# A change to a kernel

A Trainium2 kernel in Tile. Each change is traced through the code before it is run; then its result is given, and at the end why.

## The reference

~~~python
import math
import jax, jax.numpy as jnp
from jax import lax
import numpy as np
D_MODEL = 1024
BATCH = 1
SEQ = 2048
DEPTH = 1
N_MEM = 256
D_MIX = D_MODEL
RET_WIDTH = D_MIX // 2
RET_HEADS = 4
RET_HEAD_DIM = RET_WIDTH // RET_HEADS
POOL_WIDTH = D_MIX - RET_WIDTH
POOL_WINDOWS = (2, 4, 8, 16)
POOL_GROUP = POOL_WIDTH // len(POOL_WINDOWS)
IN_COLS = 4 * RET_WIDTH + POOL_WIDTH
CHUNK = 128
ROPE_BASE = 10000.0
XA_HEADS = 4
XA_HEAD_DIM = D_MODEL // XA_HEADS
D_FF = ((8 * D_MODEL // 3 + 255) // 256) * 256
CONV_WIDTH = 3
EPS = 1e-6
kernel_name = "hybrid_retention_pool_trunk"
def rmsnorm(x, g):
    x32 = x.astype(jnp.float32)
    y = x32 * lax.rsqrt(jnp.mean(x32 * x32, axis=-1, keepdims=True) + EPS)
    return (y * g.astype(jnp.float32)).astype(x.dtype)
def rope(t, positions):
    dh = t.shape[-1]
    inv_freq = jnp.exp(-math.log(ROPE_BASE) * jnp.arange(0, dh, 2, dtype=jnp.float32) / dh)
    ang = positions.astype(jnp.float32)[..., None] * inv_freq
    cos = jnp.cos(ang)[:, :, None, :].astype(t.dtype)
    sin = jnp.sin(ang)[:, :, None, :].astype(t.dtype)
    t1, t2 = jnp.split(t, 2, axis=-1)
    return jnp.concatenate([t1 * cos - t2 * sin, t2 * cos + t1 * sin], axis=-1)
def retention(q, k, v, positions):
    B, S, _ = q.shape
    H, Dh = RET_HEADS, RET_HEAD_DIM
    dt = q.dtype
    N = S // CHUNK
    q = rope(q.reshape(B, S, H, Dh), positions)
    k = rope(k.reshape(B, S, H, Dh), positions) * (Dh ** -0.5)
    v = v.reshape(B, S, H, Dh)
    def to_chunks(t):
        return t.reshape(B, N, CHUNK, H, Dh).transpose(0, 3, 1, 2, 4)
    qc, kc, vc = to_chunks(q), to_chunks(k), to_chunks(v)
    lg = jnp.log1p(-jnp.exp2(-5.0 - jnp.arange(H, dtype=jnp.float32)))
    idx = jnp.arange(CHUNK, dtype=jnp.float32)
    diff = idx[:, None] - idx[None, :]
    dmat = jnp.where(diff >= 0, jnp.exp(lg[:, None, None] * jnp.maximum(diff, 0.0)), 0.0).astype(dt)
    zeta = jnp.exp(lg[:, None] * (CHUNK - 1 - idx)).astype(dt)
    xi = jnp.exp(lg[:, None] * (idx + 1.0)).astype(dt)
    chunk_decay = jnp.exp(lg * CHUNK).astype(dt)
    scores = jnp.einsum('bhnid,bhnjd->bhnij', qc, kc) * dmat[:, None]
    intra = jnp.einsum('bhnij,bhnjv->bhniv', scores, vc)
    kv = jnp.einsum('bhnjd,bhnjv->nbhdv', kc * zeta[:, None, :, None], vc)
    def step(state, kv_n):
        return state * chunk_decay[None, :, None, None] + kv_n, state
    _, states_before = lax.scan(step, jnp.zeros((B, H, Dh, Dh), dt), kv)
    cross = jnp.einsum('bhnid,nbhdv->bhniv', qc, states_before) * xi[:, None, :, None]
    return (intra + cross).transpose(0, 2, 3, 1, 4).reshape(B, S, H, Dh)
def head_rmsnorm(y, g):
    B, S, H, Dh = y.shape
    y32 = y.astype(jnp.float32)
    y32 = y32 * lax.rsqrt(jnp.mean(y32 * y32, axis=-1, keepdims=True) + EPS)
    return (y32.reshape(B, S, H * Dh) * g.astype(jnp.float32)).astype(y.dtype)
def pool_mixer(u, w, scale):
    B, S, _ = u.shape
    u32 = u.astype(jnp.float32)
    cs = jnp.cumsum(u32, axis=1)
    t1 = jnp.arange(1, S + 1, dtype=jnp.int32)
    groups = []
    for gi, wlen in enumerate(POOL_WINDOWS):
        c = cs[:, :, gi * POOL_GROUP:(gi + 1) * POOL_GROUP]
        lower = jnp.concatenate([jnp.zeros((B, wlen, POOL_GROUP), jnp.float32), c[:, :S - wlen]], axis=1)
        count = jnp.minimum(t1, wlen).astype(jnp.float32)[None, :, None]
        mean = (c - lower) / count
        groups.append(mean - u32[:, :, gi * POOL_GROUP:(gi + 1) * POOL_GROUP])
    pooled = jnp.stack(groups, axis=2).astype(u.dtype)
    out = jnp.einsum('bsgc,gcd->bsgd', pooled, w).reshape(B, S, POOL_WIDTH)
    return out * scale
def cross_attn(h, mem_n, wq, wkv, wo):
    B, S, _ = h.shape
    q = (h @ wq).reshape(B, S, XA_HEADS, XA_HEAD_DIM)
    k, v = jnp.split(mem_n @ wkv, 2, axis=-1)
    k = k.reshape(B, N_MEM, XA_HEADS, XA_HEAD_DIM)
    v = v.reshape(B, N_MEM, XA_HEADS, XA_HEAD_DIM)
    s = jnp.einsum('bshd,bmhd->bhsm', q, k).astype(jnp.float32) * (XA_HEAD_DIM ** -0.5)
    p = jax.nn.softmax(s, axis=-1).astype(v.dtype)
    o = jnp.einsum('bhsm,bmhd->bshd', p, v).reshape(B, S, D_MODEL)
    return o @ wo
def conv_glu_ffn(h, w_up, conv_w, conv_b, w_down):
    a = h @ w_up
    S = a.shape[1]
    a1 = jnp.pad(a, ((0, 0), (1, 0), (0, 0)))[:, :S]
    a2 = jnp.pad(a, ((0, 0), (2, 0), (0, 0)))[:, :S]
    c = conv_w[0] * a2 + conv_w[1] * a1 + conv_w[2] * a + conv_b
    gate, val = jnp.split(c, 2, axis=-1)
    return (jax.nn.silu(gate) * val) @ w_down
def setup_inputs(seed: int = 0) -> dict:
    key = jax.random.key(seed)
    ks = jax.random.split(key, 24)
    def nrm(k, shape, scale):
        return jax.random.normal(k, shape, jnp.float32) * scale
    L = DEPTH
    x = nrm(ks[0], (BATCH, SEQ, D_MODEL), 1.0)
    mem = nrm(ks[1], (BATCH, N_MEM, D_MODEL), 1.0)
    offs = jax.random.randint(ks[2], (BATCH, 1), 0, 1024, dtype=jnp.int32)
    positions = (offs + jnp.arange(SEQ, dtype=jnp.int32)[None, :]).astype(jnp.int32)
    return {
        "x": x,
        "mem": mem,
        "positions": positions,
        "mix_norm_g": 1.0 + nrm(ks[3], (L, D_MODEL), 0.02),
        "w_in": nrm(ks[4], (L, D_MODEL, IN_COLS), D_MODEL ** -0.5),
        "ret_gn_g": 1.0 + nrm(ks[5], (L, RET_WIDTH), 0.02),
        "pool_w": nrm(ks[6], (L, len(POOL_WINDOWS), POOL_GROUP, POOL_GROUP), POOL_GROUP ** -0.5),
        "pool_scale": 0.5 + nrm(ks[7], (L, POOL_WIDTH), 0.1),
        "w_out": nrm(ks[8], (L, D_MIX, D_MODEL), (2.0 * D_MIX) ** -0.5),
        "xa_norm_g": 1.0 + nrm(ks[9], (L, D_MODEL), 0.02),
        "mem_norm_g": 1.0 + nrm(ks[10], (D_MODEL,), 0.02),
        "xa_wq": nrm(ks[11], (L, D_MODEL, D_MODEL), D_MODEL ** -0.5),
        "xa_wkv": nrm(ks[12], (L, D_MODEL, 2 * D_MODEL), D_MODEL ** -0.5),
        "xa_wo": nrm(ks[13], (L, D_MODEL, D_MODEL), (2.0 * D_MODEL) ** -0.5),
        "ffn_norm_g": 1.0 + nrm(ks[14], (L, D_MODEL), 0.02),
        "ffn_w_up": nrm(ks[15], (L, D_MODEL, 2 * D_FF), D_MODEL ** -0.5),
        "ffn_conv_w": nrm(ks[16], (L, CONV_WIDTH, 2 * D_FF), CONV_WIDTH ** -0.5),
        "ffn_conv_b": nrm(ks[17], (L, 2 * D_FF), 0.01),
        "ffn_w_down": nrm(ks[18], (L, D_FF, D_MODEL), (2.0 * D_FF) ** -0.5),
        "final_norm_g": 1.0 + nrm(ks[19], (D_MODEL,), 0.02),
    }
def reference(x, mem, positions, mix_norm_g, w_in, ret_gn_g, pool_w, pool_scale, w_out,
              xa_norm_g, mem_norm_g, xa_wq, xa_wkv, xa_wo, ffn_norm_g, ffn_w_up,
              ffn_conv_w, ffn_conv_b, ffn_w_down, final_norm_g):
    mem_n = rmsnorm(mem, mem_norm_g)
    R = RET_WIDTH
    for l in range(DEPTH):
        h = rmsnorm(x, mix_norm_g[l])
        proj = h @ w_in[l]
        q, k, v, g, u = jnp.split(proj, [R, 2 * R, 3 * R, 4 * R], axis=-1)
        y_ret = jax.nn.silu(g) * head_rmsnorm(retention(q, k, v, positions), ret_gn_g[l])
        y_pool = pool_mixer(u, pool_w[l], pool_scale[l])
        x = x + jnp.concatenate([y_ret, y_pool], axis=-1) @ w_out[l]
        x = x + cross_attn(rmsnorm(x, xa_norm_g[l]), mem_n, xa_wq[l], xa_wkv[l], xa_wo[l])
        x = x + conv_glu_ffn(rmsnorm(x, ffn_norm_g[l]), ffn_w_up[l], ffn_conv_w[l],
                             ffn_conv_b[l], ffn_w_down[l])
    return rmsnorm(x, final_norm_g)
_drawn_inputs = setup_inputs
def setup_inputs(seed=0):
    import zlib
    import numpy as np
    out = dict(_drawn_inputs(seed))
    spreads = {}
    factors = {'mix_norm_g': 4.544,
     'ret_gn_g': 8.0,
     'xa_norm_g': 8.0,
     'mem_norm_g': 8.0,
     'ffn_norm_g': 15.086,
     'ffn_conv_b': 30.091,
     'final_norm_g': 8.057}
    for name, (base, spread) in spreads.items():
        noise = np.random.default_rng([zlib.crc32(name.encode()), seed]).standard_normal(out[name].shape)
        drawn = base * np.exp(spread * noise) if base else spread * noise
        out[name] = __import__('jax').numpy.asarray(drawn.astype(out[name].dtype))
    for name, factor in factors.items():
        out[name] = (out[name] * factor).astype(out[name].dtype)
    return out
~~~

## The kernel

This version passes the check below. Parts that the changes do not touch are left out, as marked.

~~~python
import bisect
import collections
import math
import random
from contextlib import ExitStack
import concourse.bass as bass
import concourse.tile as tile
from concourse import mybir
from concourse._compat import with_exitstack
F32 = mybir.dt.float32
F32R = mybir.dt.float32r
F16 = mybir.dt.float16
# ... lines 13 to 17 left out
P = 128
D = 1024
KT = D // P
SEQ = 2048
NMEM = 256
T = 1024
SUB = 512
NB = SEQ // T
# ... lines 26 to 34 left out
TOP, TOP4 = 15, 13
# ... lines 36 to 49 left out
class Arena:
    def __init__(self, width):
        self.width, self.at, self.freed, self.clock, self.low = width, [], {}, 1, 1 << 30
        self.tiles = []
    def add(self, t, slots):
        self.tiles.append(t)
        for i in range(slots):
            self.freed[len(self.at)] = 0
            self.at.append((len(self.tiles) - 1, i))
# ... lines 59 to 63 left out
    def take(self, n=1, far=False):
        far = len(self.tiles) - 1 if far or n >= 8 else 0
        best = None
        for i in self.freed:
            w, c = self.at[i]
            if n == 1 or (n == 2 and i + 1 in self.freed and self.at[i + 1][0] == w) or (c % n == 0 and self.whole(i, n)):
                split = w > 0 and (n < 8 and self.whole(i, 8)) + (n < 4 and self.whole(i, 4))
                key = (w != far, split, max(self.freed[i + j] for j in range(n)), i)
                if best is None or key < best:
                    best = key
        assert best is not None, f"no room for {n} of {len(self.freed)}"
        i = best[-1]
        for j in range(n):
            del self.freed[i + j]
        self.low = min(self.low, len(self.freed))
        return Region(self, i, n)
class Region:
    def __init__(self, arena, first, n):
        self.arena, self.first, self.n = arena, first, n
        t, c = arena.at[first]
# ... lines 84 to 86 left out
        self.h = self.r.bitcast(F16) if t.dtype == F32 else None
    def pair(self, j=0, w=SUB):
        at = 2 * SUB * j
        return self.h[:, at : at + w], self.h[:, at + w : at + 2 * w]
    def free(self):
        for j in range(self.n):
            assert self.first + j not in self.arena.freed
            self.arena.freed[self.first + j] = self.arena.clock
            self.arena.clock += 1
# ... lines 96 to 109 stand in the diff
        n *= c
    return n
class Operand:
    def __init__(self, a, rings):
        b = a.bass_ap
        t = b.tensor
        self.name, self.dtype = t.name, str(b.dtype).split(".")[-1]
        self.ap = [(int(s), int(c)) for s, c in b.ap]
        self.off, self.n = int(b.offset), _count(self.ap)
        self.dram_row = rings["dram"].get(t.name)
        self.dram = self.dram_row is not None or type(t).__name__ != "Tile"
# ... lines 121 to 125 left out
    def keys(self):
# ... lines 127 to 129 left out
        if self.dram:
# ... lines 131 to 140 left out
        at = [self.off % self.row]
# ... lines 142 to 180 left out
        self.before, self.behind = {}, {}
# ... lines 182 to 208 left out
    lines, at = collections.defaultdict(Times), {}
# ... lines 210 to 221 left out
        at[v] = t
    return at
def ordered(tc, rings):
    nodes, last, readers = [], {}, collections.defaultdict(list)
    users, turns = collections.defaultdict(list), collections.defaultdict(list)
    for ins in tc.nc.cur_bb.bb.instructions:
# ... lines 228 to 231 left out
        for a in v.reads + v.outs:
            if a.ring is not None and a.name not in users:
                tag, bufs = a.ring
                turns[tag].append(a.name)
# ... lines 236 to 241 left out
            users[a.name].append(v)
# ... lines 243 to 247 left out
        for k in rk:
            readers[k].append(v)
# ... lines 250 to 255 left out
        nodes.append(v)
# ... lines 257 to 274 left out
    def moved(seed, rank, at):
        rnd = random.Random(seed)
        line = sorted((at[v], v.step) for v in nodes if v.engine == "PE")
        gaps = [(b, b - a - w) for (a, w), (b, _) in zip(line, line[1:]) if b - a - w > 50]
        mid = rnd.choices([g for g, _ in gaps], [w for _, w in gaps])[0] + rnd.uniform(-0.8, 0.2) * SPAN
# ... lines 280 to 284 left out
    rank, at = again(forwards(latest))
    for seed in MOVES:
        rank, at = moved(seed, rank, at)
    before = {}
# ... lines 289 to 296 left out
        before[v.engine] = v
@with_exitstack
def trunk(ctx, tc, xT, memT, pos, w_qkgu, w_v, wkv, wqT, wo, wout_r, wout_p, poolT, w_up, w_dn, vecs, consts, outT):
    nc = tc.nc
    pe, act, dve, pool, sp = nc.tensor, nc.scalar, nc.vector, nc.gpsimd, nc.sync
# ... lines 302 to 309 left out
    S = Arena(SUB)
# ... lines 311 to 314 left out
    sp.dma_start(vc, vecs)
# ... lines 316 to 320 left out
    mixg, xag, memg, ffng, fing = (vec(KT) for _ in range(5))
    pscale, gng = vec(4), vec(4)
    cw_at = o
    cw = [vec(2 * NF) for _ in range(3)]
# ... lines 325 to 331 left out
    dmat = [cst(P) for _ in range(HEADS)]
# ... lines 333 to 336 left out
    turns = {"dram": {}}
    def dram(name, shape):
        t = drp.tile(shape, F32, tag=name, name=name)
        turns["dram"][t.name] = math.prod(shape[shape.index(P) + 1 :])
        return t
# ... lines 342 to 349 left out
        dve.memset(more[:, 0:1], 0.0)
        S.add(more, 2 * n)
    X1d = dram("X1d", [NB, KT, P, T])
    X2d = dram("X2d", [NB, KT, P, T])
    Yd = dram("Yd", [KT, P, T])
    Gd = dram("Gd", [NB, NF, P, T])
    Md = dram("Md", [2, KT, P, SUB])
    VWd = dram("VWd", [KT, P, KT, P])
    rope_d = dram("rope_d", [NB, 3, P, SUB])
# ... lines 359 to 364 stand in the diff
    WDd = dram("WDd", [3, KT // 2, 7, P, SUB])
    state = tile_of("state", [P, HEADS, P])
    halo = tile_of("halo", [P, EARLY + LATE, 2, 2])
    phalo = tile_of("phalo", [P, 4, 16])
    ones = tile_of("ones", [P, P])
    ones16 = tile_of("ones16", [P, P], BF16)
    sq = tile_of("sq", [P, 320])
    sq_at = [0]
    scl_t = tile_of("scl_t", [P, 400])
# ... lines 374 to 381 left out
    def counts(n=1):
        sq_at[0] += n
        assert sq_at[0] <= 320
        return sq[:, sq_at[0] - n : sq_at[0]]
    rings = {"mm": [0, 1, 2, 3], "aux": [4, 5, 6], "side": [7]}
    def bank(kind):
        i = rings[kind].pop(0)
        rings[kind].append(i)
        return ring(psp.tile([P, SUB], F32, tag=f"bank{i}", name=nm(kind)), f"bank{i}", 1)
    SUM_ENG, SQ_ENG = dve, dve
    def mmps():
        return bank("mm")
# ... lines 394 to 405 left out
    def stt(out, a, s, b, op0=ALU.mult, op1=ALU.add):
        dve.scalar_tensor_tensor(out=out, in0=a, scalar=s, in1=b, op0=op0, op1=op1)
    def bcast(v, n):
        return v.rearrange("p (a o) -> p a o", o=1).to_broadcast([P, v.shape[1], n])
    def squared(src, col):
        junk = S.take()
        act.activation(junk.f[:, : src.shape[-1]], src, AF.Square, accum_out=col)
        junk.free()
    def power(cols, top):
        s, inv = column(), column()
        e, b = small(1), ring(smp.tile([P, 1], BF16, tag="sb", name=nm("sb"), bufs=4), "sb", 4)
        if cols.shape[1] > 1:
            with nc.allow_low_precision("a bound within one part in 256"):
                dve.reduce_sum(out=b, in_=cols, axis=AX.X)
        else:
            dve.tensor_copy(b, cols)
        ps = bank("side")[:, :1]
        pe.matmul(ps, ones16, b, start=True, stop=True)
        ts(dve, e.bitcast(I32), ps.bitcast(I32), 24, ALU.logical_shift_right)
        ts(dve, s.bitcast(I32), e.bitcast(I32), -float(1 << 23), ALU.mult, float((189 + top) << 23), ALU.add)
        ts(dve, inv.bitcast(I32), e.bitcast(I32), float(1 << 23), ALU.mult, float((65 - top) << 23), ALU.add)
        return s, inv
    def high(src, hi, scale=None):
        if scale is None:
            act.activation(hi, src, AF.Copy)
        else:
            act.activation(hi, src, AF.Identity, scale=scale)
    def low(src, hi, lo, scale=None):
        if scale is None:
            tt(dve, lo, src, hi, ALU.subtract)
        else:
            stt(lo, src, scale, hi, ALU.mult, ALU.subtract)
    def cut(src, pr, scale=None):
        high(src, pr[0], scale)
        low(src, *pr, scale)
    def passes(ps, lhs, rhs, start, stop, more=False):
        (lh, ll), (rh, rl) = lhs, rhs
        pe.matmul(ps, lh, rh, start=start, stop=False, skip_group_check=more)
        pe.matmul(ps, lh, rl, start=False, stop=False, skip_group_check=more)
        pe.matmul(ps, ll, rh, start=False, stop=stop, skip_group_check=more)
    def load(src, far=False):
        r = S.take(far=far)
        sp.dma_start(r.f[:, : src.shape[-1]], src)
        return r
    def rsqrt(y, v):
        t = small(v.shape[1])
        ts(dve, y.bitcast(I32), v.bitcast(I32), -0.5, ALU.mult, 1597463007.0, ALU.add)
        for _ in range(3):
            tt(dve, t, y, y, ALU.mult)
            stt(t, t, -0.5, v, ALU.mult, ALU.mult)
            stt(y, t, 1.5, y, ALU.add, ALU.mult)
    def stats(sums, kind="side"):
        cols = [ap[:, t * P : (t + 1) * P] for ap in sums for t in range(ap.shape[1] // P)]
        n = len(cols)
        ps = bank(kind)
        for t, ap in enumerate(cols):
# ... lines 462 to 473 left out
        ps = bank(kind)[:, :n]
# ... lines 475 to 477 left out
    def tokens_norm(acc, out, scale=1.0):
        y = stats([r.f for r in acc])
        for r in acc:
# ... lines 481 to 486 left out
        for s in range(NS):
            ps = spread(ds[s])
            r = S.take()
            act.activation(r.f, ps, AF.Copy, scale=scale)
            out.append(r)
            yield
    def squares(n, src, acc, eng):
        if n == 0:
            act.activation(acc, src, AF.Square)
        else:
            q = S.take()
            act.activation(q.f, src, AF.Square)
            tt(eng, acc, acc, q.f, ALU.add)
            q.free()
    behind, sides = [iter(())], []
    def finish():
        for _ in behind[0]:
            pass
    def beside(gen, rate=1.0, after=0):
        sides.append([gen, rate, -after * rate])
    def drain(gen=None):
        for s in list(sides):
            if gen is None or s[0] is gen:
                for _ in s[0]:
                    pass
                sides.remove(s)
# ... lines 513 to 521 left out
    scales = {}
    waiting, loaded, ready = [], [], []
    def begin():
        key, srcs, top = waiting.pop(0)
        raw = [load(src) for src in srcs]
# ... lines 527 to 532 left out
    def fetch():
        if not loaded:
            begin()
        key, raw, c, top = loaded.pop(0)
        if c is not None:
            scales[key] = power(c, top)
        up, inv = scales[key]
# ... lines 540 to 544 left out
    def want(key, srcs, top=TOP):
        waiting.append((key, srcs, top))
# ... lines 547 to 552 left out
    def unit(key, rhs, evac, extra=None, ahead=1, order=range(4)):
        while not ready:
            fetch()
        k0, hs, inv = ready.pop(0)
# ... lines 557 to 561 left out
        if extra is not None:
            both = column()
            tt(dve, both, inv, extra, ALU.mult)
            inv = both
        ps = [mmps() for _ in range(NS)]
# ... lines 567 to 582 left out
    def folded_weights():
# ... lines 584 to 595 left out
        raws, first = [], []
        for h in range(2):
            raws.append(S.take(2))
            sp.dma_start(raws[h].f.rearrange("p (k m) -> p k m", m=NMEM), memT.rearrange("(k p) m -> p k m", p=P)[:, 4 * h : 4 * h + 4])
            if h == 0:
                first = [load(flat(wkv[0])[:, i * SUB : (i + 1) * SUB]) for i in range(2)]
        sp.dma_start(cs_t, consts)
        for h in range(2):
# ... lines 604 to 609 left out
            if h == 0:
# ... lines 611 to 616 left out
                first = hs
# ... lines 618 to 637 left out
        def project(n, hs=None):
            hs = hs or pairs_of(flat(wkv[n]))
            ps = mmps()[:, :NMEM]
            for k in range(KT):
                w = [hs[k // 4].r[:, i * SUB + (k % 4) * P : i * SUB + (k % 4 + 1) * P] for i in range(2)]
                passes(ps, w, (mh[:, k], ml[:, k]), k == 0, k == KT - 1)
# ... lines 644 to 646 left out
        def row_pairs(src):
            u = FD.take(2)
            for i in range(2):
                r = load(src[:, i * SUB : (i + 1) * SUB])
# ... lines 651 to 653 left out
        def keep(dst, t, n):
            sp.dma_start(dst, t.f.rearrange("p (n c) -> p n c", n=n))
# ... lines 656 to 660 left out
        begun = [project(0, first)]
        norm = memory_norm()
        next(norm)
        begun.append(project(1))
        next(norm)
        begun.append(project(2))
# ... lines 667 to 685 left out
        for h in range(HEADS):
            dp = [row_pairs(wqT[(2 * h + dt) * P : (2 * h + dt + 1) * P, :]) for dt in range(2)]
            for k2 in range(KT // 2):
                ps = bank("side")
                for j in range(2):
                    for dt in range(2):
                        k = 2 * k2 + j
                        w = [dp[dt].r[:, i * T + k * P : i * T + (k + 1) * P] for i in range(2)]
                        passes(ps[:, j * NMEM : (j + 1) * NMEM], w, (kp4[:, 2 * h + dt, 0], kp4[:, 2 * h + dt, 1]), dt == 0, dt == 1)
                t = S.take()
                for j in range(2):
                    k = 2 * k2 + j
                    act.activation(t.f[:, j * NMEM : (j + 1) * NMEM], ps[:, j * NMEM : (j + 1) * NMEM], AF.Identity, scale=xag[:, k : k + 1])
                squared(t.f, mq[:, 4 * h + k2 : 4 * h + k2 + 1])
                keep(Md[h // 2, 2 * k2 : 2 * k2 + 2, :, (h % 2) * NMEM : (h % 2 + 1) * NMEM].rearrange("k p m -> p k m"), t, 2)
# ... lines 701 to 704 left out
            if h == HEADS - 1:
                kk.free()
                scales["M"] = power(mq, TOP4)
            yield
        for h in range(HEADS):
            dp = [row_pairs(wo[(2 * h + dt) * P : (2 * h + dt + 1) * P, :]) for dt in range(2)]
            for mt in range(2):
                for nh in range(2):
                    ps = bank("side")
                    for dt in range(2):
                        lh = [vp4[:, 2 * h + dt, i, mt * P : (mt + 1) * P] for i in range(2)]
                        w = [dp[dt].r[:, i * T + nh * SUB : i * T + (nh + 1) * SUB] for i in range(2)]
                        passes(ps, lh, w, dt == 0, dt == 1)
                    t, at = S.take(), 4 * h + 2 * mt + nh
                    if nh:
                        act.activation(t.f, ps, AF.Identity, scale=rn[:, mt : mt + 1])
                    else:
                        ts(dve, t.f, ps, rn[:, mt : mt + 1], ALU.mult)
                    squared(t.f, vwq[:, at : at + 1])
                    keep(tiles4(VWd, nh, 2 * h + mt), t, 4)
# ... lines 725 to 728 left out
            if h == HEADS - 1:
                vv.free()
                got = power(vwq, TOP4)
                ts(dve, got[1], got[1], 2.0**-PROB, ALU.mult)
                for j in range(KT // 2):
                    scales["vw", j] = got
# ... lines 735 to 737 left out
        sp.dma_start(r3, poolT.rearrange("g p c -> p g c"))
# ... lines 739 to 742 left out
        for g in range(4):
            u = row_pairs(wout_p[g])
            for nh in range(2):
                ps = bank("side")
                lh = [pw.r[:, i * SUB + g * P : i * SUB + (g + 1) * P] for i in range(2)]
                passes(ps, lh, [u.r[:, i * T + nh * SUB : i * T + (nh + 1) * SUB] for i in range(2)], True, True)
                t = S.take()
                act.activation(t.f, ps, AF.Copy)
                keep(tiles4(WPd, nh, g), t, 4)
# ... lines 752 to 755 left out
    gains = {}
    def gain(name, g, top):
        c = counts()
        junk = S.take()
        act.activation(junk.f[:, :KT], g, AF.Square, accum_out=c)
        junk.free()
        s, inv = power(c, top - 5)
        out = column(KT)
        ts(dve, out, g, s, ALU.mult)
# ... lines 765 to 776 stand in the diff
                    keep[k, s] = x
                yield
        yield from tokens_norm(acc, rb)
        fours = [{} for _ in range(4)]
        for i in range(2 * KT):
            j, h, s = (i % 8 // 2, i // 8, i % 2) if keep else (i // 4, i // 2 % 2, i % 2)
# ... lines 783 to 792 stand in the diff
        for r in rb:
            r.free()
        if keep is not None:
            rest.append(fours)
    def sums_of(four, j, xc):
        return seven(four, keeper(xc, j, far=True), (1, 2, 4, 6))
    def x_sums(rest, xc):
        for fours in rest:
            for j in range(4):
                yield from sums_of(fours[j], j, xc)
        rest.clear()
    def rope_tables(b):
# ... lines 805 to 807 left out
        for s in range(NS):
            at = b * T + s * SUB
            sp.dma_start(pi[64 * s : 64 * s + 64], pos[0:1, at : at + SUB].to_broadcast([64, SUB]))
        A, B1, B2, S_, N_ = (S.take() for _ in range(5))
# ... lines 812 to 827 left out
        stt(sm, b1, r20[0] * 2.0**-20, b3)
        stt(sm, b2, r8[0] * 2.0**-8, sm)
# ... lines 830 to 835 left out
        stt(sm, n, -tau[0], sm)
        for i in (1, 2):
            yield
            stt(a, b1, r20[i] * 2.0**-20, a)
            stt(a, b2, r8[i] * 2.0**-8, a)
            stt(a, n, -tau[i], a)
# ... lines 842 to 845 left out
        for i in range(3):
            stt(sm, n, -tau[i], sm)
# ... lines 848 to 852 left out
        act.activation(b1, sm, AF.Sin, scale=-1.0)
        stt(n, sm, -1.0, sm, ALU.mult, ALU.max)
        act.activation(sm, n, AF.Sin, bias=half_pi, scale=-1.0)
        N_.free()
        for i, r in enumerate((S_, B1, B2)):
            sp.dma_start(rope_d[b, i], r.f)
            r.free()
        yield
    def rope_block(b):
        out = []
        for s in range(NS):
            rows = slice(64 * s, 64 * s + 64)
            c, n = S.take(), S.take()
            for hf in range(2):
                to = slice(64 * hf, 64 * hf + 64)
                sp.dma_start(c.f[to], rope_d[b, 0][rows])
                sp.dma_start(n.f[to], rope_d[b, 1 + hf][rows])
# ... lines 870 to 903 stand in the diff
            gs[g][s] = e or S.take()
            act.activation(gs[g][s].f, src, AF.Silu, scale=iv)
        return take
    def heads_of(b, qk, cs):
        def take(g, s, src, e, iv):
            finish()
            if not cs:
                cs.extend(rope_block(b))
            c, sn = cs[s]
            t, d = S.take(), e or S.take()
            for lo in (0, 64):
                to, at = slice(lo, lo + 64), slice(64 - lo, 128 - lo)
                act.activation(t.f[to], src[at], AF.Identity, scale=iv[at])
            tt(dve, t.f, t.f, sn.f, ALU.mult)
            stt(d.f, src, iv, c.f, ALU.mult, ALU.mult)
            tt(dve, d.f, d.f, t.f, ALU.add)
            t.free()
            qk[g][s] = d
        return take
    def retention(b, h, qkg, v, mix, col):
        q, k, gs = qkg
        st = state[:, h]
        def part(ap, c):
            return ap[:, c * P : (c + 1) * P]
        def four(ap):
            return ap.rearrange("p (c i) -> p c i", c=4)
        class Half:
            def __init__(self, s):
                self.s = s
# ... lines 933 to 939 stand in the diff
                    pe.matmul(part(sc, c), self.ch(k, c), self.ch(q, c), start=True, stop=True)
                for c in range(4):
                    pe.transpose(part(kt, c), self.ch(k, c), ident)
                self.pr, self.kn = S.take(), S.take()
                dm = dmat[h].rearrange("p (o i) -> p o i", o=1).to_broadcast([P, 4, P])
                tt(dve, four(self.pr.f), four(sc), dm, ALU.mult)
                act.activation(self.kn.f, kt, AF.Identity, scale=zeta[:, h : h + 1])
            def states(self):
                self.kv = aux()
                for c in range(4):
                    pe.matmul(part(self.kv, c), part(self.kn.f, c), self.vch(c), start=True, stop=True)
                self.cur = [None if b == 0 and self.s == 0 else st]
                for c in range(3):
                    nxt = part(self.kn.f, c)
                    if self.cur[c] is None:
                        dve.tensor_copy(nxt, part(self.kv, c))
                    else:
                        stt(nxt, self.cur[c], decay[h], part(self.kv, c))
                    self.cur.append(nxt)
            def values(self):
                y = aux()
                for c in range(4):
                    pe.matmul(part(y, c), part(self.pr.f, c), self.vch(c), start=True, stop=self.cur[c] is None)
                    if self.cur[c] is not None:
                        pe.matmul(part(y, c), self.ch(q, c), self.cur[c], start=False, stop=True)
                stt(st, self.cur[3], decay[h], part(self.kv, 3))
                for c in range(4):
                    act.activation(part(self.pr.f, c), part(y, c), AF.Square, accum_out=ss[:, 4 * self.s + c : 4 * self.s + c + 1])
                act.activation(self.kn.f, y, AF.Copy)
            def mixed(self):
                mt = aux()
                for c in range(4):
                    act.activation(part(self.kn.f, c), part(self.kn.f, c), AF.Identity, scale=ss[:, 4 * self.s + c : 4 * self.s + c + 1])
                for c in range(4):
                    pe.transpose(part(mt, c), part(self.kn.f, c), ident)
                t = mix[h, self.s] = self.pr
                stt(t.f, mt, gng[:, h : h + 1], gs[self.s].f, ALU.mult, ALU.mult)
                squared(t.f, col[:, 2 * h + self.s : 2 * h + self.s + 1])
# ... lines 978 to 985 left out
        a.values()
# ... lines 987 to 990 left out
        c.values()
# ... lines 992 to 1000 left out
    def pools_of(b, groups, mix, col):
        held = {}
        def take(i, s, src, e, iv):
            u = S.take(2)
            act.activation(u.f[:, 16 : 16 + SUB], src, AF.Identity, scale=iv)
            if e is not None:
                e.free()
            held[i, s] = u
            if (i, 0) in held and (i, 1) in held:
                for s in range(NS):
                    pooled(groups[i], s, held[i, s])
            elif s == 0:
                pooled(groups[i], s, u)
                held.pop((i, s))
                held[i, 0] = None
        def pooled(g, s, u):
# ... lines 1017 to 1019 left out
            bufs = [S.take(2) for _ in range(2 if g else 1)]
# ... lines 1021 to 1036 left out
            else:
                stt(out.f, d, 1.0 / w, cur, ALU.mult, ALU.subtract)
            squared(out.f, col[:, 8 + 2 * g + s : 8 + 2 * g + s + 1])
# ... lines 1040 to 1042 left out
    def mix_tokens(mix, col, scale, xc, far):
        scale.append(power(col, TOP4))
        yield
        for j in range(4):
            yield from seven({(h, s): mix[j + 4 * h, s] for h in range(2) for s in range(NS)}, keeper(xc, j, scale[0][0], far))
    def attention_tokens(b, xc):
        rb = []
        yield from tokens_norm(acc1[b], rb, float(1 << NORMED))
        for j in range(4):
            four = {}
            for h in range(2):
                for s in range(NS):
                    d = four[h, s] = load(X1d[b, j + 4 * h][:, s * SUB : (s + 1) * SUB])
                    tt(dve, d.f, d.f, rb[s].f, ALU.mult)
                    yield
            yield from seven(four, keeper(xc, j))
        for r in rb:
            r.free()
    def score_weights(M):
        for i in range(7):
            for j in range(4):
                M[i, j] = load(MCd[j, i])
            yield
    def attention(X, M, prob):
        scl, nscl = column(), column()
        ts(dve, scl, scales["M"][1], 2.0 ** -(NORMED + 4), ALU.mult)
        ts(dve, nscl, scales["M"][1], -(2.0 ** -(NORMED + 4)), ALU.mult)
        todo = collections.deque()
        def softmax(e, src):
            mx, sm = small(2), small(2)
            dve.reduce_max(out=mx, in_=src.rearrange("p (h m) -> p h m", h=2), axis=AX.X)
# ... lines 1074 to 1094 left out
        for t in range(4):
            bank_of, e = {}, [None] * 4
            for i in range(7):
# ... lines 1098 to 1101 left out
                for j in range(4):
                    x2 = [a[:, t * P : (t + 1) * P] for a in X[i, j].pair()]
# ... lines 1104 to 1143 left out
        for _ in range(7):
# ... lines 1145 to 1150 left out
    def keeper(xc, j, scale=None, far=False):
# ... lines 1152 to 1155 left out
    def seven(four, keep, which=range(7)):
# ... lines 1157 to 1184 left out
    pending, later, sums, clock, due_at = [], [], [], [0], []
# ... lines 1186 to 1192 left out
    class Member:
        def __init__(self, key, loads, halves, blocks, source=None, sink=None):
# ... lines 1195 to 1215 left out
        def make(self, i):
            w = self.n * P
            if i == 0:
                self.weigh()
            if self.source is not None:
                self.made[i] = S.take()
                sp.dma_start(self.made[i].f[:, :w], self.source[i][:, :w])
                return
            a11, a12, a21, a22 = (self.raw[k].f[:, :w] for k in ((0, 0), (0, 1), (1, 0), (1, 1)))
            if i == 1:
                tt(SUM_ENG, a21, a21, a22, ALU.add)
            elif i == 2:
                tt(SUM_ENG, a11, a21, a11, ALU.subtract)
            elif i == 4:
                tt(SUM_ENG, a21, a22, a11, ALU.subtract)
            elif i == 5:
                tt(SUM_ENG, a12, a12, a11, ALU.subtract)
            self.made[i] = S.take()
            cut((a11, a21, a11, a12, a21, a12, a22)[i], self.made[i].pair(w=w), self.up)
            if self.sink is not None:
                sp.dma_start(self.sink[i][:, :w], self.made[i].f[:, :w])
            for k in {4: [(1, 0)], 5: [(0, 1), (0, 0)], 6: [(1, 1)]}.get(i, ()):
                self.raw[k].free()
# ... lines 1239 to 1334 left out
        def __init__(self, at, b, tiles, take, then=None, **kept):
# ... lines 1336 to 1356 left out
        def __init__(self, key, b, j, loads, src, dst, acc, extra=None, **kept):
# ... lines 1358 to 1369 left out
            def take(q, ps):
                y = self.y[q].f
                stt(y, ps, self.inv, y)
# ... lines 1373 to 1383 left out
    class Down(Member):
# ... lines 1385 to 1394 left out
            def take(q, ps):
                y = Y[b, self.j, q].f
                if self.at == 0 and i in (0, 1, 2, 6):
                    act.activation(y, ps, AF.Identity, scale=self.inv2)
                else:
                    stt(y, ps, self.inv2, y)
# ... lines 1401 to 1455 left out
        def norm(self):
            rb, done = [], list(sums)
            sums.clear()
            def steps():
                yield from tokens_norm(done, rb)
                for n in range(KT):
                    for s in range(NS):
                        t = load(Yd[n][:, s * SUB : (s + 1) * SUB])
                        yield
                        tt(dve, t.f, t.f, rb[s].f, ALU.mult)
                        sp.dma_start(self.outputs(n, s), t.f)
# ... lines 1467 to 1469 left out
            beside(steps(), 1.0)
        def norm_half(self, s):
            ps = spread(diagonals(stats([sums[s].f], "mm"), spare.pop()), "mm")
# ... lines 1473 to 1475 left out
        def last_outputs(self, s, ps, r):
            for n in range(KT):
# ... lines 1478 to 1482 left out
                (act if n % 2 else sp).dma_start(self.outputs(n, s), v)
# ... lines 1484 to 1493 left out
    def down_tokens(b, at, k0, halves, xc):
        c = gsq[b][:, k0 : k0 + 2 * halves]
        gscale[b, at] = power(c, TOP4)
        yield
        for j in range(halves):
            four = {}
            for g in range(2):
                for s in range(NS):
                    four[g, s] = load(Gd[b, k0 + j + g * halves][:, s * SUB : (s + 1) * SUB])
            yield
            yield from seven(four, keeper(xc, j, gscale[b, at][0]))
    class Round:
        def __init__(self, members, free, prep=None, n=None):
            self.members, self.free, self.prep, self.n = members, free, prep, n
    def run(rounds, xcs_of, first=FIRST, ahead=AHEAD):
        items = [(r, m, i) for r, rd in enumerate(rounds) for m in rd.members for i in range(7)]
        members = [m for rd in rounds for m in rd.members]
        made, fetched = 0, 0
        for at, (r, m, i) in enumerate(items):
            rd = rounds[r]
            if m is rd.members[0] and i == 0:
                if rd.prep is not None:
                    drain(rd.prep)
                if r + 1 < len(rounds) and rounds[r + 1].prep is not None:
                    beside(rounds[r + 1].prep, rounds[r + 1].n)
            while made < len(items) and made <= max(at + (AHEAD_DOWN if isinstance(m, Down) else ahead), first):
                _, m2, i2 = items[made]
                while fetched < len(members) and (not m2.raw or (fetched <= members.index(m2) + 1 and i2 >= 3)):
                    members[fetched].fetch()
                    fetched += 1
                m2.make(i2)
                made += 1
# ... lines 1526 to 1532 left out
        drain()
    def kept(f):
        return WUd[f if f < EARLY else f - NF + EARLY + LATE]
    gsq = [counts(NF) for _ in range(NB)]
    gscale, took, Y, spare = {}, {}, {}, []
    X, XA, XC = ([{} for _ in range(NB)] for _ in range(3))
    mix, mcol, XM = ([{} for _ in range(NB)] for _ in range(3))
    mscale = [[] for _ in range(NB)]
    acc1, acc2 = ([[None] * NS for _ in range(NB)] for _ in range(2))
    prob = [{} for _ in range(NB)]
    def project_inputs(b, v, hook):
        kept = lambda at: {"source" if b else "sink": WId[at]}
# ... lines 1545 to 1555 left out
        for p in range(2):
            gs = [[None] * NS for _ in range(2)]
            members.append(In(2 + p, b, (8 + 2 * p, 9 + 2 * p), gates_of(gs), **kept(2 + p)))
            members += [head(2 * p + g, [[None] * NS for _ in range(2)], gs[g]) for g in range(2)]
        run([Round(members, [b])], [X], 4, 4)
    def output_member(b, j, **kept):
        loads = [[flat(wout_r[2 * j + g]), flat(WPd[2 * j + g])] for g in range(2)]
        return Out("out", b, j, loads, lambda n, s: x_tile(b, n, s), X1d, acc1[b], lambda: mscale[b][0][1], **kept)
    def value_member(b, j, **kept):
        loads = [halves_of(VWd[2 * j + g], 4) for g in range(2)]
        return Out("vw", b, j, loads, lambda n, s: X1d[b, n][:, s * SUB : (s + 1) * SUB], X2d, acc2[b], **kept)
    def score_member(j):
        return Member("M", [[Md[g, j], Md[g, j + 4]] for g in range(2)], 4, [], sink=MCd[j])
    def weights_of(members):
        for m in members:
            m.ahead = lambda: None
            m.fetch()
            for _ in range(3):
                yield
            for i in range(7):
                m.make(i)
                m.made[i].free()
# ... lines 1578 to 1580 left out
    class Strip:
        def __init__(self, region, j):
            self.region, self.j = region, j
        def pair(self):
            return self.region.pair(self.j)
        def free(self):
            if self.j == 3:
                self.region.free()
    def attend(b):
        xc = {(i, j): Strip(prob[b][i], j) for i in range(7) for j in range(4)}
        run([Round([value_member(b, j, source=VCd[j]) for j in range(KT // 2)], [b])], [{b: xc}], 4, 4)
    todo = folded_weights()
# ... lines 1593 to 1631 stand in the diff
    project_inputs(1, v, lambda h: None)
    M = {}
# ... lines 1634 to 1640 stand in the diff
    beside(score_weights(M), 0.25)
    project_outputs(0)
    beside(attention_tokens(0, XA[0]), 1.8)
    project_outputs(1)
    for b in range(NB):
        if b:
            beside(weights_of([Up(f, [0], sink=kept(f)) for f in range(EARLY)]), 1.4)
        else:
            beside(weights_of([value_member(0, j, sink=VCd[j]) for j in range(KT // 2)]), 1.4)
        last = attention(XA[b], M, prob[b])
        for r in XA[b].values():
            r.free()
        beside(last, 2.0)
        if b:
            for r in M.values():
                r.free()
            beside(mlp_tokens(0, XC[0]), 1.8)
        else:
            beside(attention_tokens(1, XA[1]), 1.8)
        drain(last)
        attend(b)
    rings.update(mm=[0, 1, 2, 3, 4, 5, 6], side=[7])
    def rounds():
        both = list(range(NB))
        out, xcs = [], []
        def add(members, free, prep=None, n=None, xc=XC):
            out.append(Round(members, free, prep, n))
            xcs.append(xc)
        early, late = range(EARLY), range(NF - LATE, NF)
        parts = list(enumerate(((0, 3), (6, 4), (14, 4))))
        def down_weights():
            for at, (k0, n) in parts:
                for j in range(KT // 2):
                    m = Down(0, j, at, k0, n, sink=WDd[at, j])
                    m.fetch()
                    for _ in range(3):
                        yield
                    for i in range(7):
                        m.make(i)
                        m.made[i].free()
# ... lines 1681 to 1684 left out
        add([Up(f, [0], sink=kept(f)) for f in late], [0], down_weights(), 0.52)
        add([Up(f, [1], source=kept(f)) for f in late], [1])
        for b in both:
            for at, (k0, n) in parts:
                xc = {}
                rate = (8 * n + 2) / (7 * len(out[-1].members))
                add([Down(b, j, at, k0, n, source=WDd[at, j]) for j in range(KT // 2)], [b], down_tokens(b, at, k0, n, xc), rate, {b: xc})
# ... lines 1692 to 1694 left out
_INS = ["xT", "memT", "pos", "w_qkgu", "w_v", "wkv", "wqT", "wo", "wout_r", "wout_p", "poolT", "w_up", "w_dn", "vecs", "consts"]
def _constants():
# ... lines 1697 to 1702 left out
    for h in range(HEADS):
        cols.append(np.where(causal, np.exp(-lg[h] * (i + 1.0))[:, None] * dh, 0.0))
# ... lines 1705 to 1713 left out
    cols.append(np.broadcast_to(1.0 / np.arange(1.0, 17.0), (P, 16)))
    return np.concatenate([c.astype(np.float32) for c in cols], axis=1)
def _layout(inputs):
    import numpy as np
    a = {k: np.asarray(v) for k, v in inputs.items()}
    def tiles(w):
        k, n = w.shape
        return w.reshape(k // P, P, n // P, P).transpose(2, 1, 0, 3)
    def cols(v):
        return v.reshape(-1, P).T
    w_in, w_out = a["w_in"][0], a["w_out"][0]
    r = HEADS * P
    per = [cols(a[n].reshape(-1)) for n in ("mix_norm_g", "xa_norm_g", "mem_norm_g", "ffn_norm_g", "final_norm_g", "pool_scale", "ret_gn_g")]
    per += [cols(a["ffn_conv_w"][0, j]) for j in range(3)] + [cols(a["ffn_conv_b"][0])]
    got = {
        "xT": a["x"][0].T,
# ... lines 1730 to 1736 stand in the diff
        "wout_r": tiles(w_out[:r]),
        "wout_p": w_out[r:].reshape(4, P, D),
        "poolT": a["pool_w"][0].transpose(0, 2, 1),
        "w_up": tiles(a["ffn_w_up"][0]),
        "w_dn": tiles(a["ffn_w_down"][0]),
        "vecs": np.concatenate(per, axis=1),
        "consts": _constants(),
    }
    return {k: np.ascontiguousarray(v) for k, v in got.items()}
def kernel(**inputs):
# ... lines 1747 to 1751 left out
    args = [nc.dram_tensor(n, arrays[n].shape, mybir.dt.from_np(arrays[n].dtype), kind="ExternalInput").ap() for n in _INS]
    args.append(nc.dram_tensor("outT", (D, SEQ), F32, kind="ExternalOutput").ap())
# ... lines 1754 to 1757 left out
~~~

## The check

Each version is built for the chip and then run in the instruction-level simulator with its race detector on. The run must end, and the outputs must be finite and agree with the reference within bounds. A version can fail by a data race, a semaphore race, a deadlock, NaN or inf, wrong values, a read of memory that it has not written, or a refusal by the build. The simulator fills memory that was never written with NaN and refuses most reads of bytes that still belong to an earlier tile. Tile gives a tile its slot at its first write; tiles of one tag take their slots in the order in which the code first writes them, while other ready work may be reordered; a deadlock over slots is found when the kernel is built.

## Change 1, to the kernel above

~~~diff
--- before.py
+++ after.py
@@ -96,14 +96,7 @@
 BYTES = {"float32": 4, "float32r": 4, "float16": 2, "bfloat16": 2, "int32": 4}
 LANES = 64
 SPAN, SHIFTS = 60e3, (150, 400, 1200)
-MOVES = (
-    10000, 10001, 10002, 10003, 10009, 10013, 10014, 10015, 10016, 10017, 10018, 10021, 10023,
-    10025, 10026, 10028, 10029, 10030, 10031, 10033, 10034, 10037, 10038, 10039, 10040, 10043,
-    10048, 10055, 10059, 10066, 10069, 10070, 10072, 10075, 10077, 10085, 10087, 10088, 10089,
-    10090, 10094, 10107, 10110, 10112, 10114, 10121, 10122, 10125, 10135, 10139, 10148, 10150,
-    10155, 10157, 10172, 10202, 10206, 10208, 10212, 10214, 10224, 10228, 10250, 10264, 10265,
-    10270, 10271, 10274, 10315, 10332, 10334, 10338, 10345,
-)
+MOVES = ()
 def _count(ap):
     n = 1
     for _, c in ap[1:]:
@@ -359,6 +352,7 @@
     WPd = dram("WPd", [KT, P, 4, P])
     VCd = dram("VCd", [KT // 2, 7, P, SUB])
     MCd = dram("MCd", [KT // 2, 7, P, SUB])
+    Vd = dram("Vd", [2, 7, P, SUB])
     WId = dram("WId", [KT, 7, P, SUB])
     WOd = dram("WOd", [KT // 2, 7, P, SUB])
     WUd = dram("WUd", [EARLY + LATE, 7, P, SUB])
@@ -765,12 +759,12 @@
         gains[name] = out, inv
     def x_tile(b, k, s):
         return xT[k * P : (k + 1) * P, b * T + s * SUB : b * T + (s + 1) * SUB]
-    def x_block(b, xc, xv, rest, keep=None):
+    def x_block(b, xc, rest, keep=None):
         acc, rb = [S.take() for _ in range(NS)], []
         for k in range(KT):
             for s in range(NS):
                 x = load(x_tile(b, k, s))
-                squares(k, x.f, acc[s].f, pool if b == 0 else dve)
+                squares(k, x.f, acc[s].f, dve)
                 if keep is None:
                     x.free()
                 else:
@@ -783,10 +777,9 @@
             k = j + 4 * h
             fours[j][h, s] = x = keep[k, s] if keep else load(x_tile(b, k, s))
             stt(x.f, x.f, gains["mix"][0][:, k : k + 1], rb[s].f, ALU.mult, ALU.mult)
-            r = xv[k, s] = S.take(far=True)
-            cut(x.f, r.pair())
             if (h, s) != (0, 1):
-                xc[(0, None, 3, 5)[2 * h + s], j] = r
+                r = xc[(0, None, 3, 5)[2 * h + s], j] = S.take(far=True)
+                cut(x.f, r.pair())
             yield
             if keep is None and i % 4 == 3:
                 yield from sums_of(fours[j], j, xc)
@@ -870,34 +863,51 @@
             out.append((c, n))
         return out
     def value_weights():
-        raw = [load(w_v[k]) for k in range(KT)]
-        if "v" not in scales:
-            c = counts(KT)
-            for k in range(KT):
-                squared(raw[k].f, c[:, k : k + 1])
-            scales["v"] = power(c, TOP)
-        out = []
-        for r in raw:
-            out.append(S.take(far=True))
-            cut(r.f, out[-1].pair(), scales["v"][0])
-            r.free()
-        return out
-    def values(b, X, wp):
+        if "v" in scales:
+            out = [[S.take(far=True) for _ in range(2)] for _ in range(7)]
+            for i in range(7):
+                for g in range(2):
+                    sp.dma_start(out[i][g].f, Vd[g, i])
+            return out
+        ms = [Member("v", [[w_v[j, g, h] for h in range(2)] for g in range(2)], 4, [], sink=Vd[j]) for j in range(2)]
+        c = counts(8)
+        for n, m in enumerate(ms):
+            for g, h in ((0, 0), (1, 0), (1, 1), (0, 1)):
+                m.raw[g, h] = load(m.loads[g][h])
+            for i, r in enumerate(m.raw.values()):
+                squared(r.f, c[:, 4 * n + i : 4 * n + i + 1])
+        scales["v"] = power(c, TOP4)
+        for i in range(7):
+            for m in ms:
+                m.make(i)
+        return [[m.made[i] for m in ms] for i in range(7)]
+    def values(b, X, W):
         inv = column()
         tt(dve, inv, scales["v"][1], gains["mix"][1], ALU.mult)
-        v = [S.take() for _ in range(KT)]
-        for t0 in range(0, KT, 2):
-            ps = [mmps() for _ in range(2)]
-            for h in range(2):
-                for t in (t0, t0 + 1):
-                    for k in range(4 * h, 4 * h + 4):
-                        x2 = [a[:, t % 4 * P : (t % 4 + 1) * P] for a in X[k, t // 4].pair()]
-                        passes(ps[t - t0], x2, wp[k].pair(), k == 0, k == KT - 1)
+        v, w = {}, 2 * P
+        for p in range(2):
+            bank_of = {}
+            for i in range(7):
+                at = "ABACABA"[i]
+                if i in (0, 1, 3):
+                    bank_of[at] = mmps()
+                ps = bank_of[at]
+                for c in range(2):
+                    t = 2 * p + c
+                    for j in range(4):
+                        x2 = [a[:, t * P : (t + 1) * P] for a in X[i, j].pair()]
+                        w2 = [a[:, j % 2 * w : (j % 2 + 1) * w] for a in W[i][j // 2].pair()]
+                        passes(ps[:, c * w : (c + 1) * w], x2, w2, j + c == 0 and i in (0, 1, 3), j == 3, c > 0 or i in (2, 4, 5, 6))
+                q = (0, 3, 1, 0, 3, 1, 2)[i]
+                if i in (0, 1, 2, 6):
+                    v[p, q] = S.take()
+                    act.activation(v[p, q].f, ps, AF.Identity, scale=inv)
+                else:
+                    stt(v[p, q].f, ps, inv, v[p, q].f)
+                if p:
+                    for r in W[i]:
+                        r.free()
                 step()
-            for t in (t0, t0 + 1):
-                act.activation(v[t].f, ps[t - t0], AF.Identity, scale=inv)
-        for u in wp:
-            u.free()
         return v
     def gates_of(gs):
         def take(g, s, src, e, iv):
@@ -933,7 +943,7 @@
             def ch(self, r, c):
                 return part(r[self.s].f, c)
             def vch(self, c):
-                return part(v[4 * self.s + c].f, h)
+                return part(v[c // 2, h // 2 * 2 + self.s].f, 2 * (c % 2) + h % 2)
             def scores(self):
                 sc, kt = aux(), aux()
                 for c in range(4):
@@ -1593,39 +1603,35 @@
     def folded(n):
         for _ in range(n):
             next(todo, None)
-    first, XV = {}, [{} for _ in range(NB)]
+    first = {}
     rest = []
     gain("mix", mixg, TOP4)
     gain("ffn", ffng, TOP4)
-    block = x_block(0, X[0], XV[0], rest, first)
+    block = x_block(0, X[0], rest, first)
     for n in range(2 * KT):
         folded(1)
         for _ in range(2):
             next(block, None)
     for _ in block:
         pass
-    def project_values(b, rate):
-        sums = x_sums(rest, X[b])
-        beside(sums, rate)
-        v = values(b, XV[b], value_weights())
-        drain(sums)
-        for j in range(4):
-            XV[b][j, 1].free()
-        return v
+    def project_values(b):
+        for _ in x_sums(rest, X[b]):
+            pass
+        return values(b, X[b], value_weights())
     mcol[0], mcol[1] = counts(16), counts(16)
     beside(rope_tables(0), 2.0)
     beside(todo, 0.55)
-    v = project_values(0, 3.5)
+    v = project_values(0)
     def opened(h):
         if h == 0:
             drain(todo)
             released("FD", NFD)
-            beside(x_block(1, X[1], XV[1], rest), 1.2)
+            beside(x_block(1, X[1], rest), 1.2)
     project_inputs(0, v, opened)
     beside(rope_tables(1))
-    v, old = project_values(1, 1.0), v
+    v, old = project_values(1), v
     finish()
-    for r in old:
+    for r in old.values():
         r.free()
     beside(weights_of([output_member(0, j, sink=WOd[j]) for j in range(KT // 2)] + [score_member(j) for j in range(4)]), 1.3)
     beside(mix_tokens(mix[0], mcol[0], mscale[0], XM[0], False), 0.6)
@@ -1634,7 +1640,7 @@
     def mixed():
         for _ in behind[0]:
             yield
-        for r in v:
+        for r in v.values():
             r.free()
         yield from mix_tokens(mix[1], mcol[1], mscale[1], XM[1], True)
     beside(mixed(), 1.6)
@@ -1730,7 +1736,7 @@
         "memT": a["mem"][0].T,
         "pos": a["positions"],
         "w_qkgu": np.concatenate([tiles(w_in[:, : 2 * r]), tiles(w_in[:, 3 * r :])], axis=0),
-        "w_v": w_in[:, 2 * r : 3 * r].reshape(KT, P, r),
+        "w_v": w_in[:, 2 * r : 3 * r].reshape(2, 2, 2, P, 2, r // 2).transpose(1, 4, 0, 3, 2, 5).reshape(2, 2, 2, P, r),
         "wkv": tiles(a["xa_wkv"][0]),
         "wqT": a["xa_wq"][0].T,
         "wo": a["xa_wo"][0],
~~~

### Trace

1. The hunks, in order.
   - `MOVES = ()` empties the seed list.
   - `Vd` is a new DRAM tile [2, 7, P, SUB].
   - `x_block` loses `xv`, squares on `dve`, and cuts only three of four blocks.
   - `value_weights` builds seven combinations through two `Member` objects, or reloads them from `Vd`.
   - `values` runs seven products over PSUM banks of ring `mm` and returns a dict `v[p, q]`.
   - `vch` gets new indices.
   - The driver drops `XV`, runs `x_sums` before `values`, and frees with `.values()`.
   - `w_v` gets a new host layout, shape (2, 2, 2, 128, 512).

2. `MOVES`. Its printed reader is `for seed in MOVES: rank, at = moved(seed, rank, at)`. With an empty tuple, `rank, at` stay as `again(forwards(latest))` left them, so both names are bound. Only the order of ready work changes. The scheduler lines left out cannot be judged; Tile still derives the dependencies.

3. `Vd`. `dram` records `math.prod(shape[shape.index(P) + 1 :])`. `P` first appears at index 2, giving 512, the true row. `sink=Vd[j]` makes `make` write `self.sink[i][:, :w]` with w = 4*128 = 512, so the whole row is written for j = 0, 1 and i = 0..6. The second call reads `Vd[g, i]` for the same 14 pairs. Each was written in the block-0 call under the same DRAM tile, and Tile orders reads after writes. The bytes are the fp16 pair moved through the fp32 view, and 512 fp32 words hold 2*512 fp16.

4. `x_block`. Does anything still need the cut of block (0, 1)? The table `(0, None, 3, 5)[2 * h + s]` gives b11→0, b21→3, b22→5; b12 has no product of its own. The fp32 tile stays in `fours[j][0, 1]` for `sums_of`, which covers (1, 2, 4, 6). Together these give all 28 keys (i, j). `squares(..., dve)` is an fp32 SBUF add, legal there.

5. Host layout. The reshape axes are (h, j, jj, p, g, c), with K = 512h + 256j + 128jj + p and column = 256g + c. `transpose(1, 4, 0, 3, 2, 5)` gives (j, g, h, p, jj, c), flattened to 512 = 256jj + c. `m.loads[g][h]` is `w_v[j, g, h]`, so g is the output half and h the contraction half. X's K tile is j + 4h, and `W[i][j // 2]` with slice `j % 2 * w`, w = 256, selects 256(j//2) + 128(j%2) = 128j. For j = 3: member 1, slice 256:512, K offset 384. It agrees.

6. Weight combinations. With raw a11, a12, a21, a22, `make` runs as follows: i=1 gives S1 = a21+a22; i=2 gives S2 = S1-a11; i=4 gives S3 = a22-S2 = a11-a21; i=5 gives S4 = a12-S2. The sequence is a11, S1, S2, a12, S3, S4, a22. All four raw keys are filled before `make(0)`, so no operand is missing. `m.fetch` is skipped. `weigh` at i=0 is left out; `scales["v"]` exists before it, as `scales["M"]` does for `score_member`. Raws are freed at i = 4, 5 and 6, each once.

7. Does the accumulation give the right blocks? `"ABACABA"` against products P1=a11·b11, P5=S1·T1, P6=S2·T2, P2=a12·b21, P7=S3·T3, P3=S4·b22, and the a22 product.
   - i=0: A=P1, v0=P1.
   - i=1: B=P5, v3=P5.
   - i=2: A=P1+P6, v1=A.
   - i=3: C=P2, v0 += P2, which is C11.
   - i=4: A += P7, v3 += A, which is C22.
   - i=5: B += P3, v1 += P5+P3, which is C12.
   - i=6: A gains the a22 product, v2=A, which is C21.

   The set (0, 1, 2, 6) is exactly the first writes of q = 0, 3, 1, 2, so no `stt` reads an unwritten tile. The sign of the i=6 sum lies in `seven`, left out, but the same X sums feed the input members with the same `make` signs.

8. PSUM flags. At i=0, c=0, j=0, start is True; the Trainium skill's PSUM page says that such a matmul clears the bits of the whole bank on the quadrants written, here all four. Columns 0:256 are then filled. At c=1 start is False on columns 256:512, whose bits are clear, so the first pass overwrites and later passes add. Could the c=1 group lose c=0's sum? No second start is issued in the bank until it is reallocated. At i=2 no start occurs, so the values from i=0 are added to. Reads by `act` or `dve` between are synchronized mid-sums, which that page allows, and engine reads leave the bits alone. `skip_group_check` is set whenever a group opens without start. Width is 512 fp32, one bank.

9. Bank ring. p=0 takes mm banks 0, 1, 2; p=1 takes 3, 0, 1. Bank 0's old tile A was last read at p=0, i=6, before p=1's B is first written, so there is no slot cycle. Could a side generator running in `step()` take `mm` banks while A is live? Printed side work uses "side", and retention uses `aux()`. The projections in `folded_weights` use `mmps`, but precede its per-head loops, and 16 `folded(1)` calls have run. Reaching A's bank would take more than one foreign allocation in a p trip. The lines 667 to 685 are unseen.

10. Output indices. Token tile c of half s sits in bank p = c//2 at column (c%2)*256; head h lies in half h//2 at offset (h%2)*128. `part(v[c // 2, h // 2 * 2 + self.s].f, 2 * (c % 2) + h % 2)` starts at 128*(2*(c%2)+h%2). For c=3, h=3, s=1: v[1, 3], columns 384:512. It matches q = 2g+s.

11. Scale and operands. `power(c, TOP4)` uses 13 rather than 15, leaving two bits for four-term sums, as `gains["mix"]` does. `counts(8)` equals the old `counts(KT)`. `stt(v, ps, inv, v)` has one PSUM tensor input, one SBUF tensor and a [P, 1] scalar, legal on the Vector engine.

12. Slots of `S`. Near the old first call: 16 `XV`, 16 raw x, up to 9 while cutting weights, then 8 weights and 8 v, about 48. The new path: 28 X after the sums, 8 raws, 10 made before the first frees, about 46; then 28+14+4 = 46, and p=1 frees two weights per product. The second call has 28+14+4 against 32+8+8, with the old v held in both. No growth is seen; the arena total is not printed, so fragmentation under `take(2)` stays unproved.

13. Lifetimes. `finish()` precedes `for r in old.values(): r.free()`, so delayed retention work has been emitted. `mixed` exhausts `behind[0]` first. `rope_tables` now gets 14 steps per call instead of 8, so its stores are emitted no later than before. `values` frees each W only when p=1, its last use.

14. Weighing. No place leads to a failure. The riskiest new access is the accumulation in bank A across i = 0, 2, 4, 6 with one start; it is closed by `j + c == 0 and i in (0, 1, 3)`. Remaining doubt lies in the unseen `weigh`, arena fragmentation and the untuned schedule. The forecast is a pass.

Verdict before the run: it passes the check (chance of passing: 86 in 100).

### Result

The version passed the check.

## Why change 1 passed

A near version gave wrong values:

~~~text
output 0 (1, 2048, 1024): relative error 7.710e-01 (under 2e-2 is asked for); farthest at (0, 1610, 998): 23.062068939208984 for -18.807777404785156
~~~

From that version to this one:

~~~diff
--- before.py
+++ after.py
@@ -898,5 +898,5 @@
                         x2 = [a[:, t * P : (t + 1) * P] for a in X[i, j].pair()]
                         w2 = [a[:, j % 2 * w : (j % 2 + 1) * w] for a in W[i][j // 2].pair()]
-                        passes(ps[:, c * w : (c + 1) * w], x2, w2, j == 0 and i in (0, 1, 3), j == 3, i in (2, 4, 5, 6))
+                        passes(ps[:, c * w : (c + 1) * w], x2, w2, j + c == 0 and i in (0, 1, 3), j == 3, c > 0 or i in (2, 4, 5, 6))
                 q = (0, 3, 1, 0, 3, 1, 2)[i]
                 if i in (0, 1, 2, 6):
~~~

The weak place is the bank shared by two column halves and several products. In `values`, bank A takes products i = 0, 2, 4, 6 and bank B takes i = 1, 5, each with c = 0 in columns 0:256 and c = 1 in 256:512. The PSUM skill page gives the deciding rule: a start matmul clears the written bits over the whole 2 KiB bank on the quadrants it writes, not only over its own columns. `j + c == 0 and i in (0, 1, 3)` therefore starts each bank once; c = 1 finds clear bits, overwrites, and sets them. Later products add to both halves.

The near version had `j == 0 and i in (0, 1, 3)`, so c = 1 started again and cleared the bits of columns 0:256. Their data stayed, so reads after i = 0, 1 and 3 were right. At i = 2 the first pass into c = 0 overwrote P1; at i = 5 it overwrote P5. Quarters q = 1, 2 and 3 thus lost terms in token tiles 0 and 2 of each half, while q = 0 stayed right. That gives finite wrong values, as in `relative error 7.710e-01`. Only these flag arguments differ between the versions. Token 1610 lies in such a tile, which fits, though retention also spreads errors to later tokens.

On a chip. No chip run of this version is shown, and a pass in the simulator leaves that open.

The trace in hindsight. The forecast was right, and step 8 decided it: one start per bank, c = 1 on clear bits. Step 12 is false twice. "10 made before the first frees" is 9, since `make(4)` of the first member frees a raw tile at once, giving 45 slots. "28+14+4 = 46" is not the peak: at p = 1, i = 0 the fifth `v` tile is taken before `W[0]` is freed, giving 47. Step 9's "p=0 takes mm banks 0, 1, 2" assumes the ring's position, though `project` pops it earlier; only the relative order is shown. Steps 6 and 7 rested on the unseen `weigh` and `seven`, step 13 on the unseen `step`. The pass settles the doubts on signs, arena space and the schedule for the simulator.

To carry over. When several accumulation groups are packed into neighbouring columns of one PSUM bank, on the same quadrants, and later matmuls add to them again, check that no matmul after the first one issued there carries the start flag, because each start clears the written bits of the neighbouring columns too.
